# A change to a kernel

A Trainium2 kernel in raw Bass. Each change is traced through the code before it is run; then its result is given, and at the end why.

## The inputs

From the reference program:

~~~python
D_MODEL = 1024
BATCH = 1
SEQ = 512
DEPTH = 1
DEC_BATCH = 8
DEC_SEQ = 4
PAST_LEN = 1024
PAGE_SIZE = 128
NSA_HEADS = 8
NSA_KV = 2
HEAD_DIM = 64
NSA_GROUP = NSA_HEADS // NSA_KV
NSA_W = NSA_HEADS * HEAD_DIM
CMP_STRIDE = 16
CMP_LEN = 2 * CMP_STRIDE
CMP_HID = 128
SEL_BLK = 64
SEL_TOPK = 16
WINDOW = 512
Q_BLOCK = 64
ROPE_THETA = 500000.0
ROPE_DIM = HEAD_DIM // 4
HG_HEADS = 4
HG_DK = 128
HG_DV = 128
HG_W = HG_HEADS * HG_DV
HG_CHUNK = 32
MIX_W = NSA_W + HG_W
MEM_LEN = 256
CA_HEADS = 4
CA_HD = D_MODEL // CA_HEADS
FFN_HID = -(-8 * D_MODEL // (3 * 256)) * 256
IN_SIZES = [NSA_W, 3 * NSA_HEADS] + [NSA_KV * HEAD_DIM] * 6 + [HG_W] * 4
N_IN = sum(IN_SIZES)
EPS = 1e-6
FORCE_SCORE = 1e4
NEG = -1e30
kernel_name = "hymba_nsa_hgrn2_decoder_step"
~~~

The reference program's inputs, by name, type and shape:

~~~text
x_prompt: float32 [1, 512, 1024]
x_sample: float32 [8, 4, 1024]
cache_cmp_k: float32 [1, 80, 128, 2, 64]
cache_cmp_v: float32 [1, 80, 128, 2, 64]
cache_sel_k: float32 [1, 80, 128, 2, 64]
cache_sel_v: float32 [1, 80, 128, 2, 64]
cache_win_k: float32 [1, 8, 512, 2, 64]
cache_win_v: float32 [1, 8, 512, 2, 64]
state_hgrn: float32 [1, 8, 4, 128, 128]
cache_mem_k: float32 [1, 8, 256, 4, 256]
cache_mem_v: float32 [1, 8, 256, 4, 256]
page_table: int32 [8, 8]
mem_prompt: float32 [1, 256, 1024]
norm_mix: float32 [1, 1024]
w_in: float32 [1, 1024, 3352]
cmp_pe_k: float32 [1, 32, 64]
cmp_w1_k: float32 [1, 2048, 128]
cmp_w2_k: float32 [1, 128, 64]
cmp_pe_v: float32 [1, 32, 64]
cmp_w1_v: float32 [1, 2048, 128]
cmp_w2_v: float32 [1, 128, 64]
nsa_out_norm: float32 [1, 512]
hg_lb_logits: float32 [2, 512]
hg_out_norm: float32 [1, 512]
w_out: float32 [1, 1024, 1024]
norm_ca: float32 [1, 1024]
norm_mem: float32 [1, 1024]
ca_wq: float32 [1, 1024, 1024]
ca_wk: float32 [1, 1024, 1024]
ca_wv: float32 [1, 1024, 1024]
ca_wo: float32 [1, 1024, 1024]
norm_ffn: float32 [1, 1024]
ffn_w_gate: float32 [1, 1024, 2816]
ffn_w_up: float32 [1, 1024, 2816]
ffn_w_down: float32 [1, 2816, 1024]
final_norm: float32 [1024]
~~~

## The kernel

This version passes the check below. Parts that the changes do not touch are left out, as marked.

~~~python
from contextlib import ExitStack
import numpy as np
import concourse.bass as bass
from concourse import mybir
F32 = mybir.dt.float32
F32R = mybir.dt.float32r
I32 = mybir.dt.int32
ALU = mybir.AluOpType
ACT = mybir.ActivationFunctionType
AX = mybir.AxisListType.X
P = 128
DM = 1024
KT = DM // P
SEQ = 512
DB, DS = 8, 4
NSMP = DB * DS
TOK = SEQ + NSMP
HALF = TOK // 2
QT = SEQ // P
# ... lines 20 to 22 left out
NH, NG, HD = 8, 2, 64
NR = NH // NG
GW = NG * HD
# ... lines 26 to 28 left out
WIN = 512
CHID = 128
HH, HK = 4, 128
MEM = 256
CH, CD = 4, 256
# ... lines 34 to 43 left out
C_Q, C_G, C_CK, C_SK, C_WK, C_HQ, C_HF, C_HI, C_HG = 0, 512, 536, 792, 1048, 1304, 1816, 2328, 2840
# ... lines 45 to 48 left out
ROWV = 88
V_MIX, V_CA, V_MEM, V_FFN, V_FIN, V_NSA, V_HG, V_LB, V_PEK, V_PEV = 0, 8, 16, 24, 32, 40, 44, 48, 56, 72
def constants():
    f = np.float32
    rows = np.arange(P)
# ... lines 54 to 80 left out
    grp = b4 * 8 + (rows % 32 // 16) * 4 + t4
    parts["gsum"] = grp[:, None] == grp[None, :]
    parts["jidx"] = np.tile(np.arange(16), (P, 1))
    parts["isg"] = np.stack([rows % 32 // 16 == 0, rows % 32 // 16 == 1], 1)
    parts["page_row"] = rows[:, None] % PROWS
    parts["bsel"] = (rows[:, None] // DS == np.arange(DB)[None, :])
    at, cols = {}, []
    n = 0
    for k, v in parts.items():
        at[k] = (n, v.shape[1])
        n += v.shape[1]
# ... lines 92 to 98 stand in the diff
    return [8] if g4 == 2 else [4 * g4 + j for j in range(4)]
def plan():
    ring, last, chunks = [], {}, []
    splits, free, signalled = [], [], [0]
    def item(*n):
        ring.append(n)
    def chunk(*n):
        chunks.append(n)
    def used(*n):
        last[n] = len(ring) - 1
# ... lines 109 to 113 left out
    def by_feature(c, n):
        chunk(c, n)
        for m in range(2):
            item(c, 2 * n + m)
            half(c, n, m, key=(c, 2 * n + m))
# ... lines 119 to 192 left out
        half(c, 1, key=(c, "s"))
# ... lines 194 to 205 left out
    item("dS", 0)
    item("dS", 1)
    item("o", 0)
    for h in range(HH):
# ... lines 210 to 218 stand in the diff
            chunk(c, n)
            item(c, n)
            half(c, n, 0)
            half(c, n, 1, key=(c, n))
            if c == "wk" and n == 0:
# ... lines 224 to 227 left out
        for x in steps:
            for u in range(2):
                item("cx", x, u)
    for n in range(4):
# ... lines 232 to 237 stand in the diff
    item("cPT", 0)
    item("cO", 0)
    item("cS", 2)
    item("cPT", 1)
    item("cO", 1)
# ... lines 243 to 246 left out
    item("cO", 2)
# ... lines 248 to 267 left out
    hold = [("h",) + x for x in CGROUPS] + [("o", i, g) for i in range(QT) for g in range(NG)]
# ... lines 269 to 281 left out
def build(nc, a, out, cat):
    ring, hold, chunk_last, chunks, splits, split_free, raws, heads = plan()
    ctx = ExitStack()
    with ctx:
        sems = {}
        def sem(name):
            if name not in sems:
                sems[name] = ctx.enter_context(nc.semaphore(name))
            return sems[name]
        base = {}
        def sb(name, cols):
            base[name] = nc.sbuf_base
            return ctx.enter_context(nc.sbuf_tensor(name, [P, cols], F32))
        RING = [ctx.enter_context(nc.psum_tensor(f"ring{k}", [P, 1024], F32)) for k in range(3)]
        HOLD = ctx.enter_context(nc.psum_tensor("hold", [P, 1024], F32))
        psum_full = sem("psum_full")
        psum_free = [sem(f"psum_free{k}") for k in range(3)]
        hold_full, hold_free = sem("hold_full"), sem("hold_free")
        X = sb("x_res", KT * TOK)[:, :].rearrange("p (k t) -> p k t", k=KT)
        H = sb("h_norm", KT * TOK)[:, :].rearrange("p (k t) -> p k t", k=KT)
        MX = sb("mix", KT * TOK)[:, :].rearrange("p (k t) -> p k t", k=KT)
        W = sb("w_ring", WRING * WSLOT)[:, :].rearrange("p (s n) -> p s n", s=WRING)
        CST = sb("cst", sum(n for _, n in cat.values()))
        GV = sb("vectors", ROWV)
# ... lines 306 to 315 left out
        WH, WL = [ctx.enter_context(nc.sbuf_tensor(n, [P, 2048], F32R))[:, :].rearrange("p (s n) -> p s n", s=2)
# ... lines 317 to 319 left out
        def take(phase, n, first=None):
# ... lines 321 to 372 left out
        T = [None] + [take("hg", HH * n).rearrange("p (h n) -> p h n", h=HH)
# ... lines 374 to 411 left out
        OPH, OPL = [rounded(n, base[over], KT * TOK).rearrange("p (k t) -> p k t", k=KT)
                    for n, over in (("operand_hi", "h_norm"), ("operand_lo", "mix"))]
        MNH, MNL = [rounded(n, base["arena"] + 4 * at, 2048).rearrange("p (k n) -> p k n", k=KT)
# ... lines 415 to 432 left out
        scr_g = nc.dram_tensor("scr_gates", (NSMP, 24), F32, kind="Internal").ap()
        scr_o = nc.dram_tensor("scr_o", (NSMP, NSAW), F32, kind="Internal").ap()
        def wsl(name):
            n = chunks[name]
            return W[:, n % WRING, :], wload[n % WRING], 16 * (n // WRING + 1)
        wload = [sem(f"weights_in{k}") for k in range(WRING)]
        rgather = [sem(f"raw_gathered{k}") for k in range(2 * RAWS)]
        rload = [sem(f"raw_in{k}") for k in range(RAWS)]
        wkv_in = [sem(f"window_in{k}") for k in range(2 * RAWS)]
        cload = [sem(f"cross_in{k}") for k in range(6)]
        sload = [sem(f"state_in{k}") for k in range(HH)]
# ... lines 444 to 452 stand in the diff
            return name[0] != "c" or name[2] < 8
        def raw_slot(name):
            return raws[name] % RAWS if name[0] == "c" else name[2] + (RAWS if name[0] == "sv" else 0)
        def raw_count(name):
            same = [x for x in raws if raw_slot(x) == raw_slot(name) and gathered_tile(x) == gathered_tile(name)]
            return (rgather if gathered_tile(name) else rload)[raw_slot(name)], 16 * (same.index(name) + 1)
        def raw_free(e, name):
            kind, rd, b = name
            if kind == "c" or (kind, rd) == ("sk", 0):
# ... lines 462 to 483 left out
        def half_of(T, x, kk=KT, cols=P):
            return T[:, x % 2, 0:kk * cols].rearrange("p (k n) -> p k n", k=kk)
        def split_slot_free(e, x):
            if x < 2:
                return
            kind, what = split_free[x - 2]
# ... lines 490 to 493 left out
        class SplitsLo:
            def __init__(self, e, ops, first):
                self.e, self.ops, self.x = e, ops, first
            def upto(self, x):
                while self.x <= x:
                    w, kk, cols, _, _ = split_view(list(splits)[self.x])
                    self.e.wait_ge(sem("weights_hi"), self.x + 1)
                    self.ops.tensor_tensor(half_of(WL, self.x, kk, cols), w,
                                           half_of(WH, self.x, kk, cols).bitcast(F32), ALU.subtract).then_inc(
                                               sem("weights_lo"), 1)
# ... lines 504 to 508 left out
        def evac(e, key):
            e.wait_ge(psum_free[ring[key] % 3], ring[key] // 3 + 1)
        def slot(key):
            return RING[ring[key] % 3]
        def freed(key):
            return psum_free[ring[key] % 3]
        block = ctx.enter_context(nc.Block())
        @block.tensor
        def _(pe):
            mm, tr = nc.tensor.matmul, nc.tensor.transpose
            def open_item(key):
                i = ring[key]
                if i >= 3:
                    pe.wait_ge(psum_free[i % 3], i // 3)
                return RING[i % 3]
# ... lines 524 to 539 left out
            passes = ((0, 0), (0, 1), (1, 0))
# ... lines 541 to 544 left out
                    pe.wait_ge(sem("weights_lo"), x + 1)
# ... lines 546 to 567 left out
            def nothing(k):
# ... lines 569 to 571 left out
                pe.wait_ge(sem("weights_lo"), x + 1)
# ... lines 573 to 581 left out
            def feature_major(c, n, ready=nothing):
                for m in range(2):
                    ps = open_item((c, 2 * n + m))
                    split_product((c, n, m), ps, range(KT), OPH, OPL, ready if m == 0 else nothing,
                                  True, True).then_inc(psum_full, 1)
# ... lines 587 to 642 left out
            def cmp_transpose(kv, n):
# ... lines 644 to 646 left out
                rows = P if n < 8 else SEQ // 8
# ... lines 648 to 815 left out
            def selected_scores(rd):
# ... lines 817 to 819 left out
                for c in range(2):
                    for b in range(4):
                        rows = slice(32 * b, 32 * b + 32)
# ... lines 823 to 964 left out
            def hg_output(h):
# ... lines 966 to 978 left out
                mm(ps[:, 512:TOK], hi[0:NSMP, QT, hs], AS_[0:NSMP, h, :], start=False, stop=True,
                   skip_group_check=True).then_inc(psum_full, 1)
            def hg_sum(h):
                ps = open_item(("osum", h))
                pe.wait_ge(sem("o_squares"), h + 1)
                for hf in range(2):
                    last = mm(ps[:, hf * 512:hf * 512 + HALF], ones[:, :], hK[:, h, hf * HALF:(hf + 1) * HALF],
                              start=True, stop=True)
                last.then_inc(psum_full, 1)
            def sample_state(h):
                open_hold(("dSs", h))
                pe.wait_ge(sem("v_diag"), h + 1)
                for c in range(2):
                    last = mm(HOLD[:, c * 512:(c + 1) * 512], kltok[0:NSMP, h, QT, :],
                              Vbd[0:NSMP, h % 2, c * 512:(c + 1) * 512], start=True, stop=True)
                last.then_inc(hold_full, 1)
            hg_output(0)
# ... lines 996 to 1004 stand in the diff
                for k in range(4):
                    for m in range(2):
# ... lines 1007 to 1016 stand in the diff
            for c in ("wk", "wv"):
                for n in range(4):
                    ps = open_item((c, n))
                    for hf in range(2):
                        x = splits[(c, n, hf)]
                        pe.wait_ge(sem("weights_lo"), x + 1)
                        for m in range(2):
                            for k in range(KH):
                                for i, (pw, px) in enumerate(passes):
                                    last = mm(ps[:, m * 256:(m + 1) * 256],
# ... lines 1027 to 1030 left out
                        last.then_inc(psum_full if hf else sem("half_used"), 1)
# ... lines 1032 to 1054 left out
            def sample_scores(x):
# ... lines 1056 to 1066 left out
                last.then_inc(hold_full if x == 7 else sem("cross_keys_used"), 1)
# ... lines 1068 to 1135 left out
            for pair in ((0, 2), (4, 6), (1, 3), (5, 7)):
# ... lines 1137 to 1139 left out
                for hf in range(2):
                    for j in range(2):
                        for b in pair:
                            q = 32 * (b // 2)
                            last = mm(HOLD[q:q + 32, hf * 512:(hf + 1) * 512], yPT[:, j, b, :],
                                      cross_in("v", b)[0][:, j, hf * 512:(hf + 1) * 512], start=(b % 2 == 0 and j == 0),
                                      stop=(b % 2 == 1 and j == 1))
                last.then_inc(hold_full if b == DB - 1 else sem("cross_values_used"), 1)
            ps = open_item(("csO",))
            pe.wait_ge(hold_free, hold[("cO",)] + 1)
            for d in range(KT):
# ... lines 1151 to 1157 stand in the diff
            def hidden(k):
                pe.wait_ge(sem("hidden"), k + 1)
            for n in range(FT // 2):
                feature_major("ffg", n, normed(2) if n == 0 else nothing)
                feature_major("ffu", n)
            for n in range(4):
                ps2 = [open_item(("ffd", 2 * n)), open_item(("ffd", 2 * n + 1))]
                for kc in range(3):
                    for m in range(2):
                        split_product(("ffd", n, kc, m), ps2[m], range(8 * kc, min(8 * kc + 8, FT)), HIDH, HIDL,
                                      hidden if n == 0 and m == 0 else nothing, kc == 0, kc == 2).then_inc(
# ... lines 1169 to 1183 left out
            first = open_item(("y", 0))
# ... lines 1185 to 1189 left out
            final_rows(first, 0, (KT - 1,)).then_inc(psum_full, 1)
            for tt in range(1, QT + 1):
                final_rows(open_item(("y", tt)), tt, range(KT)).then_inc(psum_full, 1)
        class Steps:
            def __init__(self, e, name):
                self.e, self.s, self.n = e, sem(name), 0
            def __call__(self, ins):
                ins.then_inc(self.s, 1)
# ... lines 1198 to 1203 left out
        def p4(ps, cols=256):
            return ps[:, 0:4 * cols].rearrange("p (t n) -> p t n", t=4)
        @block.scalar
        def _(act):
            fn = nc.scalar.activation
            step = Steps(act, "act_step")
            COPY, EXP = ACT.Copy, ACT.Exp
# ... lines 1211 to 1213 left out
            def copy_out(key, out_, in_):
                full(act, key)
                fn(out_, in_, COPY).then_inc(freed(key), 1)
# ... lines 1217 to 1223 left out
            def split_to(x):
                while split_next[0] <= x:
                    y = split_next[0]
                    w, kk, cols, loaded, c = split_view(list(splits)[y])
                    act.wait_ge(loaded, c)
                    split_slot_free(act, y)
                    fn(half_of(WH, y, kk, cols), w, COPY).then_inc(sem("weights_hi"), 1)
                    split_next[0] += 1
# ... lines 1232 to 1319 left out
            def cmp_rows(x, j):
                kv, g4 = CGROUPS[x]
                rows = P if g4 < 2 else SEQ // 8
# ... lines 1323 to 1329 left out
                for g in range(NG):
                    for e in range(2):
                        ins = fn(dst[e * HD:(e + 1) * HD, :, g, :], from_[g * HD:(g + 1) * HD, :, e, :], COPY)
# ... lines 1333 to 1367 left out
            def exps(n):
# ... lines 1369 to 1371 left out
                for s in range(2):
                    at = (g * NR + r) * 3 + 1 + s
                    ins = fn(Pb[:, n % 2, s * 512:s * 512 + L], ps[:, s * 512:s * 512 + L], EXP,
# ... lines 1375 to 1429 left out
            def forget(h):
                key = ("hf", h)
                full(act, key)
                fn(two(hK[:, h, :]), halves(slot(key)), EXP, scale=-1.0).then_inc(freed(key), 1)
# ... lines 1434 to 1446 left out
            act.sem_inc(sem("nsa_squares"), 1)
            rsqrt(rs5[:, 0:QT], sm5[:, 0:QT])
            rsqrt(rs5[0:NSMP, QT:QT + 1], sm5[0:NSMP, QT:QT + 1])
            act.sem_inc(sem("act_phase"), 1)
# ... lines 1451 to 1462 left out
            for h in range(HH):
# ... lines 1464 to 1466 left out
                fn(two(hF[:, h, :]), halves(slot(key)), COPY).then_inc(freed(key), 1)
# ... lines 1468 to 1470 left out
            def mixed_hi(k):
                fn(OPH[:, k, :], MX[:, k, :], COPY).then_inc(sem("mixed_hi"), 1)
# ... lines 1473 to 1475 left out
            for h in range(HH):
                key = ("klT", h)
                full(act, key)
                step(fn(kltok[:, h, 0:QT, :], slot(key)[:, 0:512].rearrange("p (c n) -> p c n", c=4), COPY))
                fn(kltok[0:NSMP, h, QT, :], slot(key)[0:NSMP, 512:640], COPY).then_inc(freed(key), 1)
# ... lines 1481 to 1484 left out
            rsqrt(mrs, msm)
            def out_squares(h):
                key = ("o", h)
# ... lines 1488 to 1503 stand in the diff
            def mem_out(c, n):
                copy_out((c, n), (mst if c == "wk" else mv)[:, :, n * 256:(n + 1) * 256],
                         slot((c, n))[:, 0:512].rearrange("p (m n) -> p m n", m=2))
            split_to(WK + 3)
            mem_out("wk", 0)
            split_to(WK + 4)
            act.wait_ge(sem("dve_phase"), 2)
            act.wait_ge(sem("store_phase"), 1)
            rsqrt(RSTD[:, :], MEAN[:, :])
            split_to(WK + 5)
# ... lines 1514 to 1530 left out
            def cross_exps(i):
                key = ("cS", i)
                act.wait_ge(sem("cross_max"), i + 1)
                for h in range(CH):
                    x = 4 * (i % 2) + h
                    ins = fn(xP[:, i % 2, h * MEM:(h + 1) * MEM], slot(key)[:, h * MEM:(h + 1) * MEM], EXP,
                             bias=xnm[:, x:x + 1], scale=CSCALE, accum_out=xden[:, x:x + 1])
                    if h == CH - 1:
                        ins.then_inc(freed(key), 1)
# ... lines 1540 to 1570 left out
            for b2 in range(2):
                ins = fn(yPT[:, :, b2::2, 16 * b2:16 * b2 + 16],
                         slot(key)[:, 0:MEM].rearrange("p (j b c n) -> p j b c n", j=2, b=DB // 2, c=2)[:, :, :, b2, :],
                         COPY)
                if b2:
                    ins.then_inc(freed(key), 1)
                else:
# ... lines 1578 to 1600 stand in the diff
            for k in range(KT):
                act.wait_ge(sem("squares"), KT + k + 1)
                fn(OPH[:, k, :], X[:, k, :], COPY, scale=GV[:, V_FFN + k:V_FFN + k + 1]).then_inc(sem("normed_hi"), 1)
            rsqrt(RSTD[:, :], MEAN[:, :])
            act.wait_ge(sem("dve_phase"), 3)
            act.wait_ge(sem("store_phase"), 2)
            F0 = splits[("ffg", 0, 0)]
            for n in range(FT // 2):
# ... lines 1609 to 1614 left out
                for m in range(2):
# ... lines 1616 to 1618 left out
                    fn(HIDH[:, j, :], htmp, COPY).then_inc(sem("hidden_hi"), 1)
# ... lines 1620 to 1622 left out
            for tt in range(0, QT + 1, 2):
# ... lines 1624 to 1626 left out
                fn(ymid[0:n, tt, :], slot(key)[0:n, :], COPY, scale=rs5[0:n, tt:tt + 1]).then_inc(freed(key), 1)
        @block.vector
        def _(dve):
            v = nc.vector
            tt_, ts, stt, cp = v.tensor_tensor, v.tensor_scalar, v.scalar_tensor_tensor, v.tensor_copy
            step = Steps(dve, "dve_step")
            gain_at = [V_MIX, V_CA, V_FFN, V_FIN]
            def square(n, k):
# ... lines 1635 to 1639 left out
                if k == KT - 2:
                    dve.sem_inc(sem("square_sums"), 1)
# ... lines 1642 to 1649 left out
            def inverse_rms(key, n, width, scratch, beside=None):
                full(dve, key)
                if n == TOK:
                    ts(two(MEAN[:, :]), halves(slot(key)), 1.0 / width, EPS, ALU.mult, ALU.add).then_inc(freed(key), 1)
                else:
                    ts(MEAN[:, 0:n], slot(key)[:, 0:n], 1.0 / width, EPS, ALU.mult, ALU.add).then_inc(freed(key), 1)
                evac(dve, key)
                dve.sem_inc(sem("mean_in"), 1)
# ... lines 1658 to 1732 left out
            for rot in range(2):
                for r in range(NR):
                    evac(dve, ("qT", rot, r))
                src = qrT if rot else qT
# ... lines 1737 to 1742 left out
            def pe_column(kv):
# ... lines 1744 to 1748 left out
                src = GV[:, V_PEK + 16 * kv:V_PEK + 16 * kv + 16].rearrange("p (h e m) -> p h e m", h=2, e=2)
                dst = XKP.rearrange("p (m a s e) -> p a s e m", m=4, a=3, e=2)[:, 2, 0:2]
                for half in range(2):
                    ins = cp(dst[:, half], src[:, half])
# ... lines 1753 to 1780 left out
            for g in range(NG):
                ins = tt_(c4[:, g], ps4[:, g], bc(cst("cadd"), 1, NR), ALU.add)
# ... lines 1783 to 1867 left out
            def sample_scores(rd):
# ... lines 1869 to 1871 left out
                for q in range(2):
                    ins = tt_(sS[:, q * 512:(q + 1) * 512].rearrange("p (j k e) -> p j k e", j=4, k=16),
# ... lines 1874 to 1943 left out
            dve.sem_inc(sem("dve_phase"), 1)
# ... lines 1945 to 1979 left out
            def take_sample_scores():
# ... lines 1981 to 1984 left out
                for L in (1, 2):
# ... lines 1986 to 1991 left out
                    ins = v.copy_predicated(acc, m, data)
# ... lines 1993 to 2001 left out
            for L in range(1, 7):
# ... lines 2003 to 2006 left out
                if L == 1:
                    dve.sem_inc(sem("forget_used"), 1)
# ... lines 2009 to 2012 left out
            dve.sem_inc(sem("gates_ready"), 1)
            for f in range(4):
                key = ("nT", f)
                full(dve, key)
                ts(MX[:, f, :], slot(key)[:, 0:TOK], GV[:, V_NSA + f:V_NSA + f + 1], None,
                   ALU.mult).then_inc(freed(key), 1)
# ... lines 2019 to 2021 left out
            dve.sem_inc(sem("scores_done"), 1)
            def mixed_lo(k):
                dve.wait_ge(sem("mixed_hi"), k + 1)
                tt_(OPL[:, k, :], MX[:, k, :], OPH[:, k, :].bitcast(F32), ALU.subtract).then_inc(sem("mixed"), 1)
# ... lines 2026 to 2028 left out
            for p in range(2):
                key = ("dS", p)
                full(dve, key)
                for c in range(QT):
                    dve.wait_ge(sem("state_steps"), 8 * p + 2 * c)
                    for x in range(2):
                        h, at = 2 * p + x, (x * QT + c) * HK
                        if c:
                            ins = stt(Sst[:, h, c, :], Sst[:, h, c - 1, :], T[7][:, h, c:c + 1],
                                      slot(key)[:, at:at + HK], ALU.mult, ALU.add)
                        else:
                            ins = cp(Sst[:, h, 0, :], slot(key)[:, at:at + HK])
                        ins.then_inc(sem("state_steps"), 1)
                dve.wait_ge(sem("state_steps"), 8 * p + 8)
                dve.sem_inc(freed(key), 1)
            def out_taken(h):
                key = ("o", h)
                dve.wait_ge(sem("o_squares"), h + 1)
                stt(MX[:, 4 + h, :], slot(key)[:, 0:TOK], GV[:, V_HG + h:V_HG + h + 1], hG[:, h, :], ALU.mult,
                    ALU.mult).then_inc(freed(key), 1)
            def out_mean(h):
                key = ("osum", h)
                full(dve, key)
                ts(two(MN[h % 2]), halves(slot(key)), 1.0 / HK, EPS, ALU.mult, ALU.add).then_inc(freed(key), 1)
                evac(dve, key)
                dve.sem_inc(sem("mean_in"), 1)
            def out_scaled(h):
                refine(RS[h % 2], MN[h % 2], hsc)
                evac(dve, ("o", h))
                tt_(MX[:, 4 + h, :], MX[:, 4 + h, :], RS[h % 2], ALU.mult).then_inc(sem("hg_out"), 1)
            def state_new(h):
                dve.wait_ge(hold_full, hold[("dSs", h)] + 1)
                dve.wait_ge(sem("state_scaled"), h + 1)
                tt_(S0[:, h, :], S0[:, h, :], HOLD[:, :], ALU.add).then_inc(hold_free, 1)
                dve.wait_ge(hold_free, hold[("dSs", h)] + 1)
                dve.sem_inc(sem("state_new"), 1)
            dve.wait_ge(sem("mem_squares"), 2)
            step(ts(msm, mss, 1.0 / DM, EPS, ALU.mult, ALU.add))
            dve.sem_inc(sem("mean_in"), 1)
            out_taken(0)
            refine(mrs, msm, mtm)
            for m in range(2):
                ts(mst[:, m, :], mst[:, m, :], mrs[:, m:m + 1], None, ALU.mult).then_inc(sem("mem_scaled"), 1)
# ... lines 2072 to 2102 stand in the diff
                    full(dve, key)
                    tt_(two(X[:, m, :]), two(X[:, m, :]), halves(slot(key)), ALU.add).then_inc(freed(key), 1)
                    evac(dve, key)
                    square(n_norm, m)
# ... lines 2107 to 2112 stand in the diff
                        dve.wait_ge(sem("weights_lo"), WK)
                        mem_lo.upto(WK)
            mem_lo = SplitsLo(dve, v, WK)
            residual("wout", 1)
# ... lines 2117 to 2119 left out
            def keys_out(x, *parts):
                for u in parts:
# ... lines 2122 to 2125 left out
                    cp(KT4[2 * (x % 2) + u], slot(key)[:, :]).then_inc(freed(key), 1)
# ... lines 2127 to 2134 left out
            def cross_scaled(i):
# ... lines 2136 to 2139 left out
                tt_(xp, xp, bc(xden[:, x], 2, MEM), ALU.mult).then_inc(sem("cross_probs"), 1)
# ... lines 2141 to 2150 left out
            dve.sem_inc(sem("cross_diag"), 1)
# ... lines 2152 to 2165 left out
            dve.wait_ge(hold_full, hold[("cS",)] + 1)
            step(v.tensor_reduce(xmx[:, 0:1], HOLD[:, 0:MEM], AX, ALU.max))
            ts(msc[:, 0:1], xmx[:, 0:1], -CSCALE, None, ALU.mult).then_inc(sem("cross_smp_max"), 1)
            dve.wait_ge(hold_free, hold[("cS",)] + 1)
            step(v.reciprocal(msc[:, 1:2], msc[:, 1:2]))
            ts(yP, yP, msc[:, 1:2], None, ALU.mult).then_inc(sem("cross_smp"), 1)
# ... lines 2172 to 2178 stand in the diff
                dve.wait_ge(sem("normed_hi"), KT * 2 + k + 1)
                stt(OPL[:, k, :], X[:, k, :], GV[:, V_FFN + k:V_FFN + k + 1], OPH[:, k, :].bitcast(F32), ALU.mult,
                    ALU.subtract).then_inc(sem("normed"), 1)
            inverse_rms(("sum", 2), TOK, DM, SQ[2][:, 0, :])
            dve.wait_ge(sem("act_phase"), 2)
            dve.wait_ge(sem("store_phase"), 2)
            for n in range(FT // 2):
                for m in range(2):
# ... lines 2187 to 2189 left out
                    tt_(two(t), two(RSTD[:, :]), halves(slot(key)), ALU.mult).then_inc(freed(key), 1)
                    evac(dve, key)
                    dve.sem_inc(sem("gate_in"), 1)
# ... lines 2193 to 2195 left out
                for m in range(2):
# ... lines 2197 to 2203 left out
                    dve.sem_inc(freed(key), 1)
                    dve.wait_ge(sem("hidden_hi"), j + 1)
                    tt_(HIDL[:, j, :], htmp, HIDH[:, j, :].bitcast(F32), ALU.subtract).then_inc(sem("hidden"), 1)
# ... lines 2207 to 2213 left out
            dve.sem_inc(sem("mean_in"), 1)
            refine(rs5, sm5, t5)
            dve.sem_inc(sem("final_rstd"), 1)
            for tt in range(1, QT, 2):
                key = ("y", tt)
                full(dve, key)
                ts(ymid[:, tt, :], slot(key)[:, :], rs5[:, tt:tt + 1], None, ALU.mult).then_inc(freed(key), 1)
        @block.gpsimd
        def _(pool):
# ... lines 2223 to 2227 left out
            def gather(count):
                for name in gather_list[gathered[0]:gathered[0] + count]:
                    raw_free(pool, name)
                    if name[0] == "c":
                        src, b = a["cache_cmp_" + "kv"[name[1]]], name[2]
                    else:
                        src, b = a["cache_sel_" + name[0][1]], 4 * name[1] + name[2]
# ... lines 2235 to 2311 left out
            def state_scaled(h):
                full(pool, ("o", h))
                x = S0[:, h, :].rearrange("p (b e) -> p b e", b=DB)
                g.tensor_tensor(x, x, bc(T[2][:, h, SEQ // DS:TOK // DS], 2, HK), ALU.mult).then_inc(
                    sem("state_scaled"), 1)
            def state_out(h):
                pool.wait_ge(sem("state_new"), h + 1)
                g.dma_start(out["s_hgrn"][0, :, h].rearrange("b d e -> d b e"),
                            S0[:, h, :].rearrange("p (b e) -> p b e", b=DB)).then_inc(sem("hg_stored"), 16)
            for n in range(2):
                for b in range(DB):
                    rows = (WIN - DS) * GW
                    src = a["cache_win_" + "kv"[n]].rearrange("l b t g d -> (l b) (t g d)")[b, DS * GW:WIN * GW]
                    dst = out["s_win_" + "kv"[n]].rearrange("l b t g d -> (l b) (t g d)")[b, 0:rows]
                    g.dma_start(dst.rearrange("(a n) -> a n", a=16),
                                src.rearrange("(a n) -> a n", a=16)).then_inc(sem("win_out"), 16)
# ... lines 2328 to 2344 left out
            pool.sem_inc(sem("store_phase"), 1)
            pool.wait_ge(sem("dve_phase"), 2)
            g.memset(qbc.rearrange("p k b n -> p (k b n)"), 0.0).then_inc(sem("cross_cleared"), 1)
            for c, name, src in (("wk", "p_mem_k", mst), ("wv", "p_mem_v", mv)):
                if c == "wv":
                    pool.wait_ge(sem("weights_lo"), WQ)
# ... lines 2351 to 2354 left out
                g.dma_start(out[name].rearrange("l b (m p) h d -> p (l b m) (h d)", p=P), src).then_inc(
                    sem("mem_k_out" if c == "wk" else "mem_v_out"), 16)
# ... lines 2357 to 2362 left out
            pool.sem_inc(sem("store_phase"), 1)
            lo.upto(len(splits) - 1)
            pool.wait_ge(sem("win_out"), 16 * 2 * DB)
        @block.sync
        def _(sp):
            def cols(name, at, n):
                return a[name][0, :, at:at + n].rearrange("(k p) n -> p k n", p=P)
            src = {("cmp",): cols("w_in", C_CK, 256), ("sel",): cols("w_in", C_SK, 256),
                   ("win",): cols("w_in", C_WK, 256), ("gate",): cols("w_in", C_G, 24)}
            for n in range(2):
                src[(f"q{n}",)] = cols("w_in", C_Q + 256 * n, 256)
                src[(f"hi{n}",)] = cols("w_in", C_HI + 256 * n, 256)
                src[("w1", n)] = a["cmp_w1_" + "kv"[n]][0].rearrange("(k p) n -> p k n", p=P)
                for c, at in (("hf", C_HF), ("hq", C_HQ), ("hg", C_HG)):
                    src[(c, n)] = cols("w_in", at + 256 * n, 256)
            for n in range(4):
                for c, name in (("wout", "w_out"), ("wk", "ca_wk"), ("wv", "ca_wv"), ("wq", "ca_wq"), ("wo", "ca_wo")):
                    src[(c, n)] = cols(name, 256 * n, 256)
                for k in range(3):
# ... lines 2382 to 2387 stand in the diff
            order = list(chunks)
            def weights(name):
                n = chunks[name]
                if n >= WRING:
# ... lines 2392 to 2397 stand in the diff
                kk, w = s.shape[1], s.shape[2]
                dst, loaded, _ = wsl(name)
                sp.dma_start(dst[:, 0:kk * w].rearrange("p (k n) -> p k n", k=kk), s).then_inc(loaded, 16)
            def prompt_rows(kv):
                name = ("c", kv, 8)
                raw_free(sp, name)
                sp.wait_ge(sem("cmp_rows_out"), 32)
                sp.dma_start(RAW[0:SEQ // 8, raw_slot(name), :], out["p_cmp_" + "kv"[kv]].rearrange(
# ... lines 2406 to 2409 left out
            for tt in range(QT):
                sp.dma_start(XST[:, tt, :], a["x_prompt"][0, tt * P:(tt + 1) * P, :]).then_inc(sem(f"x_in{tt}"), 16)
                if tt == 0:
                    sp.dma_start(XST[0:NSMP, QT, :], a["x_sample"].rearrange("b t n -> (b t) n")).then_inc(
                        sem(f"x_in{QT}"), 16)
                    sp.dma_start(CST[:, 0:P], a["tables"][:, 0:P]).then_inc(sem("ident_in"), 16)
            for name, at, rows in (("norm_mix", V_MIX, 8), ("norm_ca", V_CA, 8), ("norm_mem", V_MEM, 8),
                                   ("norm_ffn", V_FFN, 8), ("nsa_out_norm", V_NSA, 4), ("hg_out_norm", V_HG, 4)):
                sp.dma_start(VECS[at:at + rows, :], a[name][0].rearrange("(k p) -> k p", p=P)).then_inc(sem("vec_in"), 16)
            sp.dma_start(VECS[V_FIN:V_FIN + 8, :], a["final_norm"].rearrange("(k p) -> k p", p=P)).then_inc(sem("vec_in"), 16)
            sp.dma_start(VECS[V_LB:V_LB + 8, :], a["hg_lb_logits"].rearrange("l (k p) -> (l k) p", p=P)).then_inc(
                sem("vec_in"), 16)
            for n in range(2):
                sp.dma_start(VECS[V_PEK + 16 * n:V_PEK + 16 * n + 16, :], a["cmp_pe_" + "kv"[n]][0].rearrange(
                    "(k t) d -> k (t d)", t=2)).then_inc(sem("vec_in"), 16)
                sp.dma_start(w2[:, n, :], a["cmp_w2_" + "kv"[n]][0]).then_inc(sem("w2_in"), 16)
            weights(order[0])
            sp.dma_start(CST[:, P:], a["tables"][:, P:]).then_inc(sem("cst_in"), 16)
# ... lines 2428 to 2439 left out
            sp.wait_ge(hold_full, hold[("o", QT - 1, 1)] + 1)
# ... lines 2441 to 2446 left out
            sp.wait_ge(hold_full, hold[("PV", 0)] + 1)
            for b in range(4):
                window_rows(1, 1, b)
            def state(h):
                sp.dma_start(S0[:, h, :].rearrange("p (b e) -> p b e", b=DB),
                             a["state_hgrn"][0, :, h].rearrange("b d e -> d b e")).then_inc(sload[h], 16)
            sp.wait_ge(sem("smp_o"), 2)
            for b in range(4, DB):
                sp.dma_start(scr_o[DS * b:DS * b + DS, :].rearrange("t (h d) -> h t d", h=NH),
                             oacc[32 * (b - 4):32 * (b - 4) + 32, 512:576]).then_inc(sem("smp_o_out1"), 16)
# ... lines 2457 to 2474 stand in the diff
            def cross(first, end):
# ... lines 2476 to 2485 stand in the diff
            cross(6, 10)
# ... lines 2487 to 2494 stand in the diff
                if tt < QT:
                    dst, n = out["y_prompt"][0, tt * P:(tt + 1) * P, :], P
                else:
                    dst, n = out["y_sample"].rearrange("b t n -> (b t) n"), NSMP
                sp.dma_start(dst, ymid[0:n, tt, :]).then_inc(sem("y_out"), 16)
            sp.wait_ge(sem("y_out"), 16 * (QT + 1))
_OUTS = [("y_prompt", (1, SEQ, DM)), ("y_sample", (DB, DS, DM))]
_OUTS += [(f"p_{k}_{x}", (1, 1, SEQ, NG, HD)) for k in ("cmp", "sel", "win") for x in "kv"]
_OUTS += [("p_hgrn", (1, 1, HH, HK, HK)), ("p_mem_k", (1, 1, MEM, CH, CD)), ("p_mem_v", (1, 1, MEM, CH, CD))]
_OUTS += [(f"s_{k}_{x}", (1, DB, DS, NG, HD)) for k in ("cmp", "sel") for x in "kv"]
# ... lines 2505 to 2521 left out
~~~

## The check

Each version is built for the chip and then run in the instruction-level simulator with its race detector on. The run must end, and the outputs must be finite and agree with the reference within bounds. A version can fail by a data race, a semaphore race, a deadlock, NaN or inf, wrong values, a read of memory that it has not written, or a refusal by the build. The simulator fills memory that was never written with NaN and refuses most reads of bytes that still belong to an earlier tile. The race detector takes semaphore waits and drains, with what follows from them, as order. Queue order serves between TensorE's matmuls and transposes, except in the row-tile case below; on another engine it does not order a compute instruction's write after an earlier compute instruction's read, whatever the distance. It also counts as data races, when nothing orders them, two engines on one PSUM bank and 32-partition quadrant, reads included; two matmuls from different row tiles of one tiling mode into one bank and quadrant; and two Pool instructions in which different Q7 cores both read or both write the same 16 partitions, the cores being counted from each operand's start partition. A wait on an engine's compute instruction covers its earlier compute instructions. Most reads of SBUF or PSUM bytes last written under another tensor's name are refused, padding included.

## Change 1, to the kernel above

~~~diff
--- before.py
+++ after.py
@@ -92,7 +92,7 @@
         cols.append(v.astype(f))
     return at, np.ascontiguousarray(np.concatenate(cols, 1), dtype=f)
 CLOADS = [("k", 0, 0), ("k", 2, 1), ("k", 4, 2), ("k", 6, 3), ("k", 1, 4), ("k", 3, 5), ("k", 5, 0), ("k", 7, 1),
-          ("v", 0, 2), ("v", 2, 3), ("v", 4, 4), ("v", 6, 5), ("v", 1, 0), ("v", 3, 1), ("v", 5, 2), ("v", 7, 3)]
+          ("v", 0, 2), ("v", 2, 3), ("v", 4, 4), ("v", 6, 5), ("v", 1, 0), ("v", 3, 1), ("v", 5, 2)]
 SMS_AT, IMP_AT = 22, 27
 CGROUPS = [(0, 2), (0, 0), (0, 1), (1, 2), (1, 0), (1, 1)]
 def group_tiles(kv, g4):
@@ -210,9 +210,10 @@
         if h + 1 < HH:
             item("o", h + 1)
         item("osum", h)
+    by_feature("wout", 0)
     for n in range(2):
         item("mT", n)
-    for n in range(4):
+    for n in range(1, 4):
         by_feature("wout", n)
     for c in ("wk", "wv"):
         for n in range(4):
@@ -232,6 +233,7 @@
         by_feature("wq", n)
         if n in (1, 2):
             keys(n - 1)
+    chunk("cv")
     item("cS", 0)
     item("cS", 1)
     keys(2, 3)
@@ -444,9 +446,14 @@
         def block_rows(x):
             return XKP if CGROUPS[x][1] == 2 else (XKA, XKB)[CGROUPS[x][1]]
         def cross_in(kind, b):
+            if (kind, b) == ("v", DB - 1):
+                w, loaded, c = wsl(("cv",))
+                return w.rearrange("p (j n) -> p j n", j=2), loaded, c
             x = [load[:2] for load in CLOADS].index((kind, b))
             k = CLOADS[x][2]
             return RC[k], cload[k], 16 * sum(load[2] == k for load in CLOADS[:x + 1])
+        def cross_rows(ps, h):
+            return ps[:, 2 * h * P:(2 * h + 2) * P].rearrange("p (k b h t) -> p k b h t", k=2, b=DB, h=CH)[:, :, :, h, :]
         def group_bank(x):
             return HOLD[:, x % 2 * 512:x % 2 * 512 + 512]
         def gathered_tile(name):
@@ -996,9 +1003,27 @@
             for h in range(HH):
                 if h + 1 < HH:
                     hg_output(h + 1)
-                if h == HH - 1:
-                    sample_state(0)
                 hg_sum(h)
+            sample_state(0)
+            def mixed(k):
+                pe.wait_ge(sem("mixed"), k + 1)
+            first = {}
+            for rows in (range(6), (6,), (7,)):
+                for m in range(2):
+                    x = splits[("wout", 0, m)]
+                    if rows[0] == 0:
+                        first[m] = open_item(("wout", m))
+                        pe.wait_ge(sem("weights_lo"), x + 1)
+                    for k in rows:
+                        mixed(k)
+                        for i, (pw, px) in enumerate(passes):
+                            for hf in range(2):
+                                last = mm(first[m][:, hf * 512:hf * 512 + HALF], half_of((WH, WL)[pw], x)[:, k, :],
+                                          (OPH, OPL)[px][:, k, hf * HALF:(hf + 1) * HALF],
+                                          start=(k == 0 and i == 0), stop=(k == KT - 1 and i == 2),
+                                          skip_group_check=True)
+                    if rows[0] == KT - 1:
+                        last.then_inc(psum_full, 1)
             pe.wait_ge(sem("mem_scaled"), 2)
             for n in range(2):
                 ps = open_item(("mT", n))
@@ -1007,10 +1032,9 @@
                         last = tr(ps[:, k * MEM + m * P:k * MEM + (m + 1) * P],
                                   mst[:, m, (4 * n + k) * P:(4 * n + k + 1) * P], ident)
                 last.then_inc(psum_full, 1)
-            def mixed(k):
-                pe.wait_ge(sem("mixed"), k + 1)
             for n in range(4):
-                feature_major("wout", n, mixed if n == 0 else nothing)
+                if n:
+                    feature_major("wout", n)
                 if n < HH - 1:
                     sample_state(n + 1)
             pe.wait_ge(sem("mem_normed"), 1)
@@ -1151,7 +1175,7 @@
                 last = tr(ps[:, d * P:(d + 1) * P], crow[:, d * P:(d + 1) * P], ident)
             last.then_inc(psum_full, 1)
             def crossed(k):
-                pe.wait_ge(sem("crossed"), k + 1)
+                pe.wait_ge(sem("crossed"), KT + k // 2 + 1)
             for n in range(4):
                 feature_major("wo", n, crossed if n == 0 else nothing)
             norm_sum(2)
@@ -1488,16 +1512,19 @@
                 full(act, key)
                 fn(hK[:, h, :], slot(key)[:, 0:TOK], ACT.Square).then_inc(sem("o_squares"), 1)
             out_squares(0)
+            out_squares(1)
             for h in range(HH):
-                if h + 1 < HH:
-                    out_squares(h + 1)
                 rsqrt(RS[h % 2], MN[h % 2])
+                if h + 2 < HH:
+                    out_squares(h + 2)
                 if h:
                     act.wait_ge(sem("hg_out"), h)
                     mixed_hi(3 + h)
             act.wait_ge(sem("hg_out"), HH)
             mixed_hi(3 + HH)
             for k in range(KT):
+                if k % 4 == 0:
+                    split_to(splits[("wout", 1, k // 4)])
                 full(act, ("mT", k // 4))
                 fn(MNH[:, k, :], slot(("mT", k // 4))[:, k % 4 * MEM:(k % 4 + 1) * MEM], COPY,
                    scale=GV[:, V_MEM + k:V_MEM + k + 1]).then_inc(sem("mem_hi"), 1)
@@ -1578,23 +1605,19 @@
                     step(ins)
             probs_out(3)
             weighed_out(3)
+            for i in range(QT):
+                evac(act, ("cO", i))
+            act.wait_ge(sem("cross_values_used"), 2)
+            for k in range(KT):
+                fn(OPH[:, k, 0:SEQ], MX[:, k, 0:SEQ], COPY).then_inc(sem("crossed_hi"), 1)
             act.wait_ge(hold_full, hold[("cO",)] + 1)
             fn(crow, HOLD[:, :], COPY).then_inc(hold_free, 1)
             key = ("csO",)
             full(act, key)
             for h in range(CH):
-                ins = fn(MX[:, 2 * h:2 * h + 2, SEQ:TOK].rearrange("p k (b t) -> p k b t", b=DB),
-                         slot(key)[:, 2 * h * P:(2 * h + 2) * P].rearrange("p (k b h t) -> p k b h t", k=2, b=DB,
-                                                                          h=CH)[:, :, :, h, :], COPY)
-                if h < CH - 1:
-                    step(ins)
-            ins.then_inc(freed(key), 1)
-            evac(act, key)
+                fn(OPH[:, 2 * h:2 * h + 2, SEQ:TOK].rearrange("p k (b t) -> p k b t", b=DB), cross_rows(slot(key), h),
+                   COPY).then_inc(sem("crossed_hi"), 1)
             act.wait_ge(hold_free, len(hold))
-            for i in range(QT):
-                evac(act, ("cO", i))
-            for k in range(KT):
-                fn(OPH[:, k, :], MX[:, k, :], COPY).then_inc(sem("crossed_hi"), 1)
             act.sem_inc(sem("act_phase"), 1)
             split_to(splits[("ffg", 0, 1)])
             full(act, ("wo", KT - 1))
@@ -2072,31 +2095,32 @@
             out_taken(1)
             out_mean(0)
             out_taken(2)
+            out_mean(1)
             out_scaled(0)
-            out_mean(1)
             out_taken(3)
+            out_mean(2)
             mixed_lo(4)
             out_scaled(1)
-            out_mean(2)
+            out_mean(3)
             mixed_lo(5)
             out_scaled(2)
-            out_mean(3)
             mixed_lo(6)
-            state_new(0)
             out_scaled(3)
             mixed_lo(7)
-            for k in range(KT):
-                dve.wait_ge(sem("mem_hi"), k // 2 * 2 + 2)
-                key = ("mT", k // 4)
-                ins = stt(MNL[:, k, :], slot(key)[:, k % 4 * MEM:(k % 4 + 1) * MEM], GV[:, V_MEM + k:V_MEM + k + 1],
-                          MNH[:, k, :].bitcast(F32), ALU.mult, ALU.subtract)
-                if k % 4 == 3:
-                    ins.then_inc(freed(key), 1)
-                    evac(dve, key)
-                else:
-                    step(ins)
-            dve.sem_inc(sem("mem_normed"), 1)
-            dve.sem_inc(sem("dve_phase"), 1)
+            state_new(0)
+            def memory_lo():
+                for k in range(KT):
+                    dve.wait_ge(sem("mem_hi"), k // 2 * 2 + 2)
+                    key = ("mT", k // 4)
+                    ins = stt(MNL[:, k, :], slot(key)[:, k % 4 * MEM:(k % 4 + 1) * MEM], GV[:, V_MEM + k:V_MEM + k + 1],
+                              MNH[:, k, :].bitcast(F32), ALU.mult, ALU.subtract)
+                    if k % 4 == 3:
+                        ins.then_inc(freed(key), 1)
+                        evac(dve, key)
+                    else:
+                        step(ins)
+                dve.sem_inc(sem("mem_normed"), 1)
+                dve.sem_inc(sem("dve_phase"), 1)
             def residual(name, n_norm):
                 for m in range(KT):
                     key = (name, m)
@@ -2107,6 +2131,8 @@
                     if name == "ffd":
                         ts(MX[:, m, :], X[:, m, :], GV[:, V_FIN + m:V_FIN + m + 1], None, ALU.mult).then_inc(
                             sem("final_in"), 1)
+                    if name == "wout" and m == 1:
+                        memory_lo()
                     if name == "wout" and m % 2 and m < 7:
                         state_new(m // 2 + 1)
                     if name == "wout" and m == 6:
@@ -2172,7 +2198,16 @@
             dve.wait_ge(sem("cross_smp"), 1)
             for k in range(KT):
                 dve.wait_ge(sem("crossed_hi"), k + 1)
-                tt_(OPL[:, k, :], MX[:, k, :], OPH[:, k, :].bitcast(F32), ALU.subtract).then_inc(sem("crossed"), 1)
+                tt_(OPL[:, k, 0:SEQ], MX[:, k, 0:SEQ], OPH[:, k, 0:SEQ].bitcast(F32),
+                    ALU.subtract).then_inc(sem("crossed"), 1)
+            key = ("csO",)
+            for h in range(CH):
+                dve.wait_ge(sem("crossed_hi"), KT + h // 2 * 2 + 2)
+                pair = [T_[:, 2 * h:2 * h + 2, SEQ:TOK].rearrange("p k (b t) -> p k b t", b=DB) for T_ in (OPL, OPH)]
+                ins = tt_(pair[0], cross_rows(slot(key), h), pair[1].bitcast(F32), ALU.subtract)
+                ins.then_inc(sem("crossed"), 1)
+            dve.wait_ge(sem("crossed"), KT + CH)
+            dve.sem_inc(freed(key), 1)
             residual("wo", 2)
             dve.sem_inc(sem("dve_phase"), 1)
             for k in range(KT):
@@ -2382,6 +2417,7 @@
                     r1 = min(1024 * (k + 1), FFN)
                     src[("ffd", n, k)] = a["ffn_w_down"][0, 1024 * k:r1, 256 * n:256 * n + 256].rearrange(
                         "(k p) n -> p k n", p=P)
+            src[("cv",)] = a["cache_mem_v"][0, DB - 1].rearrange("(p j) h d -> p j (h d)", j=2)
             for n in range(FT // 2):
                 src[("ffg", n)] = cols("ffn_w_gate", 256 * n, 256)
                 src[("ffu", n)] = cols("ffn_w_up", 256 * n, 256)
@@ -2392,6 +2428,8 @@
                     before_ = order[n - WRING]
                     if before_ in chunk_last:
                         sp.wait_ge(psum_full, chunk_last[before_] + 1)
+                    elif before_ == ("cv",):
+                        sp.wait_ge(hold_full, hold[("cO",)] + 1)
                     else:
                         sp.wait_ge(sem("weights_lo"), max(x for name_, x in splits.items() if name_[:-1] == before_) + 1)
                 s = src[name]
@@ -2457,18 +2495,18 @@
             sp.wait_ge(sem("smp_o_out0"), 16 * 4)
             sp.wait_ge(sem("smp_o_out1"), 16 * 4)
             sp.dma_start(otok[0:NSMP, QT, :], scr_o).then_inc(sem("smp_o_in"), 16)
+            for c in order[chunks[("hq", 1)]:chunks[("hi0",)]]:
+                weights(c)
             for e in ("act_phase", "dve_phase"):
                 sp.wait_ge(sem(e), 1)
             out_at = chunks[("wout", 0)]
-            for c in order[chunks[("hq", 1)]:chunks[("hi0",)]]:
-                weights(c)
             for h in range(HH):
                 state(h)
             for c in order[chunks[("hi0",)]:out_at + 2]:
                 weights(c)
             sp.wait_ge(sem("gates_ready"), 1)
             sp.dma_start(mst, a["mem_prompt"][0].rearrange("(m p) n -> p m n", p=P)).then_inc(sem("mem_in"), 16)
-            for c in order[out_at + 2:out_at + 6]:
+            for c in order[out_at + 2:out_at + 7]:
                 weights(c)
             sp.wait_ge(sem("dve_phase"), 2)
             sp.wait_ge(sem("store_phase"), 1)
@@ -2476,10 +2514,13 @@
                 for kind, b, k in CLOADS[first:end]:
                     sp.dma_start(RC[k], a["cache_mem_" + kind][0, b].rearrange(
                         "(p j) h d -> p j (h d)", j=2)).then_inc(cload[k], 16)
-            cross(0, 4)
             cross_at = chunks[("wo", 0)]
-            for c in order[out_at + 6:cross_at + 2]:
+            for c in order[out_at + 7:cross_at + 1]:
                 weights(c)
+                if c in (("wk", 3), ("wv", 1)):
+                    cross(0 if c[0] == "wk" else 1, 1 if c[0] == "wk" else 2)
+                elif c == ("wv", 3):
+                    cross(2, 4)
             full(sp, ("wq", 7))
             cross(4, 6)
             full(sp, ("cx", 3, 1))
@@ -2487,8 +2528,8 @@
             full(sp, ("cx", 7, 1))
             cross(10, 14)
             sp.wait_ge(sem("cross_values_used"), 1)
-            cross(14, 16)
-            for c in order[cross_at + 2:]:
+            cross(14, 15)
+            for c in order[cross_at + 1:]:
                 weights(c)
             for tt in range(QT + 1):
                 evac(sp, ("y", tt))
~~~

### Trace

1. Hunks in order.
- CLOADS loses `("v", 7, 3)`, leaving 15 loads.
- The plan puts wout items 0 and 1 ahead of the mT items, and adds chunk `("cv",)` after wq3.
- `cross_in("v", 7)` now returns a W ring slot; `cross_rows` is a new view.
- PE: `sample_state(0)` follows all sums. wout 0 and 1 are accumulated together, before mT.
- PE `crossed(k)` waits `KT + k // 2 + 1`.
- ACT: squares run one head earlier, and splits of wout 1 enter the mT loop.
- ACT: the prompt part of OPH is written before `hold_full` of cO, and the sample part comes straight from csO.
- DVE: means run earlier. `memory_lo` moves into the residual at m = 1, and OPL is made in two parts.
- SP: a source and a release rule for cv, earlier weight loads, and spread cross loads.

2. Ring positions. With o0 as 0, the order is o0, o1, osum0, o2, osum1, o3, osum2, osum3, wout0, wout1, mT0, mT1, wout2. PE issues hg_output(0), then (1), sum 0, (2), sum 1, (3), sum 2, sum 3. It then opens wout 0 and wout 1, and then mT. The orders agree, and `psum_full` rises for m = 0 before m = 1 in the last `rows` trip.

3. Can PE, ACT and DVE block each other in the output-norm phase? out_taken(1) needs squares 1, which ACT issues before the first rsqrt. out_mean(0) reads osum0 and releases rsqrt(0), after which ACT squares head 2. out_taken(2) follows; osum1 needs o1 freed, which out_taken(1) did. out_mean(1) releases rsqrt(1), then squares 3, then out_taken(3). o3 needs osum0 freed, osum2 needs o2, and osum3 needs osum1; each release is earlier in DVE's list. mixed_lo(4) needs mixed_hi(4), which needs `hg_out` 1 from out_scaled(0). Heads 5, 6 and 7 repeat with 2, 3 and 4. No cycle appears.

4. Are MN and RS overwritten early? out_mean(2) writes MN[0] after out_scaled(0), whose `refine` consumed rsqrt(0). out_scaled(0)'s final multiply uses RS[0], after the refinement. The body of `refine` is left out, so its internal waits cannot be read. ACT's rsqrt for h = 2 rewrites RS[0] after `act.wait_ge(sem("hg_out"), 1)` in trip h = 1. For h = 3, RS[1] is covered by `hg_out` 2 in trip h = 2. The three-deep case that would break two buffers does not occur.

5. Joint wout accumulation. Each m has its own ring slot, and each hf has its own bank (`hf * 512`). `start` is true once per bank, at k = 0, i = 0. The Trainium skill's page on PSUM says a first matmul clears the bits of its whole bank; no other group has these banks open. Rows are 0 to 5, then 6, then 7, with `mixed(k)` before each. Both halves x and x + 1 must be live, and WH/WL have two slots. The next split, wout(1, 0), needs the release of wout(0, 0), keyed to item ("wout", 0), which is signalled only at row 7.

6. Does ACT's new `split_to(splits[("wout", 1, 0)])` deadlock before the mT copies? It waits for wout item 0. PE needs mixed 8, and ACT's mixed_hi(7) is already issued. At k = 4 it waits for wout item 1, also ahead of mT on PE. Chunk wout1 is loaded by `order[chunks[("hi0",)]:out_at + 2]`. The low halves of wout 0 come from Pool at left-out lines. The printed Pool code raises `store_phase` and then waits `dve_phase` 2; a low half made only after that wait would now close a cycle. state_new(3) already depended on wout item 5, so a Pool list that stores all states before `store_phase` has those halves earlier. This fits, but the deciding line is not printed.

7. memory_lo inside the residual. mT0 takes osum3's slot. mT1 takes wout0's slot, freed by residual m = 0. wout2 takes wout1's slot, freed by m = 1. memory_lo runs after m = 1, so both mT items can be filled. Its wait `k // 2 * 2 + 2` keeps ACT out of the bank that DVE reads (two k of 256 columns per bank). sample_state(1) needs state_new(0), placed before the residual. state_new(1) comes after memory_lo, which does not need it.

8. The cv chunk. Counting from wout0: wk is 4 to 7, wv 8 to 11, wq 12 to 15, cv 16, wo0 17. SP issues 2 to 6, then 7 to 17, then the rest, with no gap. The source is [128, 2, 1024], 2048 columns, the same as a [128, 8, 256] weight chunk. PE takes the slot and count from `wsl`. W and the old RC operand both serve as moving operands, and the bytes are written under `w_ring`. Reuse waits for `hold_full` of cO, after the last v7 matmul. cv is loaded before SP's waits on cx, so PE can reach that point.

9. Cross loads. cross(0, 1), (1, 2), (2, 4), (4, 6), (6, 10), (10, 14) and (14, 15) cover all 15. The first four still follow `dve_phase` 2 and `store_phase` 1. Load 14 is v5 into slot 2, used last by v0 in pair (0, 2), which `cross_values_used` 1 covers.

10. Does ACT overwrite an RC slot in OPH's bytes while PE still reads it? The RC layout is left out. Of the first loads into the slots, loads 4 and 5, slots 4 and 5, alone wait for `full(sp, ("wq", 7))`, the last reader of OPH; slots 0 to 3 are first loaded earlier. So the candidates over h_norm are 4 and 5. Their last contents are v4 and v6, used in pair (4, 6), the second pair. `act.wait_ge(sem("cross_values_used"), 2)` closes exactly that. v1, v3, v5 and v7 lie in slots 0, 1, 2 and W. Where crow and yPT lie is not printed.

11. The csO split. `crossed_hi` gets 8 prompt increments and 4 sample ones, all from ACT. View h covers columns 256h to 256h + 255: h = 0, 1 in bank 0 and h = 2, 3 in bank 1. DVE waits for 10 for h = 0, 1 and for 12 for h = 2, 3, so ACT has left each bank before DVE reads it. The PSUM page calls even two reads on one bank a collision, and this wait is what prevents it. Each DVE operand has three free dims (k, b, t), with one input from PSUM. An existing tensor_tensor with a (j, k, e) view has that rank.

12. OPH and OPL coverage. Columns 0 to 511 come from MX after `evac(act, ("cO", i))`. Columns 512 to 543 come from csO, written under OPH and OPL. MX's sample columns are no longer read. PE waits 9 for k = 0: all prompt parts plus h = 0. For k = 7 it waits 12. DVE waits `crossed` 12 before freeing csO and before the residual, so the later ring item finds its slot.

13. SP's earlier hq1 load touches only a W slot under its own release wait. State loads still follow both phase waits. Loading wk2 before the `dve_phase` 2 wait needs only an earlier chunk's low half or product.

14. Weighing. No printed line yields a fault. The riskiest new access is ACT's early write of OPH over cross slots, closed by `cross_values_used` 2. Second is the shared csO bank, closed by the paired wait. What remains rests on unprinted layout and Pool order. The forecast is a pass.

Verdict before the run: it passes the check (chance of passing: 80 in 100).

### Result

The version passed the check. It also gave the right result on a Trainium2 chip.

## Why change 1 passed

A near version failed with a data race:

~~~text
RaceCondition: Single-core race (core 0)
WRITE(operand_hi_52) without proper synchronization with prior op READ(h_norm) which is PE instruction #4423, but this WRITE is only synchronized with PE instructions through #4414.
Prior Instruction I-5163 :  PE Matmult wait:S[cross_in5]>=32 out=[dt.float32@hold_set+65536:[[1024, 32], [1, 512]]] in=[dt.float32@h_norm_set:[[4352, 128], [1, 512]], dt.float32@arena_set+13616:[[28100, 128], [1, 32]]] start_tensor_calc=True stop_tensor_calc=False tile_size=(128, 32) tile_position=(0, 64) 
[cut]
~~~

From that version to this one:

~~~diff
--- before.py
+++ after.py
@@ -1608,4 +1608,5 @@
             for i in range(QT):
                 evac(act, ("cO", i))
+            act.wait_ge(sem("cross_values_used"), 2)
             for k in range(KT):
                 fn(OPH[:, k, 0:SEQ], MX[:, k, 0:SEQ], COPY).then_inc(sem("crossed_hi"), 1)
@@ -2202,5 +2203,5 @@
             key = ("csO",)
             for h in range(CH):
-                dve.wait_ge(sem("crossed_hi"), KT + h + 1)
+                dve.wait_ge(sem("crossed_hi"), KT + h // 2 * 2 + 2)
                 pair = [T_[:, 2 * h:2 * h + 2, SEQ:TOK].rearrange("p k (b t) -> p k b t", b=DB) for T_ in (OPL, OPH)]
                 ins = tt_(pair[0], cross_rows(slot(key), h), pair[1].bitcast(F32), ALU.subtract)
~~~

ACT now writes the prompt columns of OPH (`operand_hi`) before its wait on `hold_full` of cO. Those bytes are also `h_norm`, which PE still reads as cross values. The line that keeps this right is `act.wait_ge(sem("cross_values_used"), 2)`.

The near version lacks it, and its message names a WRITE of `operand_hi_52` against PE's READ of `h_norm`. The PE instruction has `wait:S[cross_in5]>=32`, `tile_position=(0, 64)` and `start_tensor_calc=True`. In CLOADS slot 5 takes k3 and then v6, so 32 means v6 has arrived. With `q = 32 * (b // 2)` = 64 and a starting matmul, b is 4. It is the first kind of matmul in pair (4, 6), reading v4 from slot 4. `evac(act, ("cO", i))` orders nothing after those prompt items, and the message says the write is synchronized only through #4414, short of #4423.

`cross_values_used` rises after pairs (0, 2), (4, 6) and (1, 3), so 2 covers pair (4, 6). The later values v1, v3 and v5 sit in slots 0, 1 and 2, and v7 in the W ring. The rule, an unordered write after a read by another engine, comes from the message and the check.

The trace in hindsight. The forecast was right. Step 10 decided it: from the load order it placed slots 4 and 5 over `h_norm`, found pair (4, 6) as their last use, and closed it with the wait of 2. The near run confirms `h_norm` for the matmul that is likely v4's; slot 5 remains an inference. Step 6 rested on left-out Pool lines; the pass settles its possible cycle and the joint wout order. Step 4 rested on the unprinted `refine`, step 10 on the RC, crow and yPT layout, and step 13 on unprinted release keys; the pass settles these for the simulator, and the chip run gave the right result.

To carry over. When a write is moved ahead of a full wait, list every name that shares its bytes, find each one's last reader on another engine, and check that the remaining semaphore count covers that reader.
